# A change to a kernel

A Trainium2 kernel in Tile. Each change is traced through the code before it is run; then its result is given, and at the end why.

## The inputs

From the reference program:

~~~python
D_MODEL = 1024
BATCH = 1
SEQ = 256
DEPTH = 2
MOBA_HEADS = 8
MOBA_HEAD_DIM = 64
MOBA_BLOCK = 256
MOBA_TOPK = 3
MOBA_Q_CHUNK = 32
RET_HEADS = 4
RET_DK = 64
RET_DV = 128
RET_CHUNK = 256
SSD_D_INNER = 512
SSD_HEAD_DIM = 64
SSD_HEADS = SSD_D_INNER // SSD_HEAD_DIM
SSD_GROUPS = 2
SSD_STATE = 128
SSD_CONV = 4
SSD_CHUNK = 256
SSD_XBC = SSD_D_INNER + 2 * SSD_GROUPS * SSD_STATE
SB_HEADS = 8
SB_HEAD_DIM = 64
SB_Q_BLOCK = 128
MOBA_W = MOBA_HEADS * MOBA_HEAD_DIM
RET_W = RET_HEADS * RET_DV
SB_W = SB_HEADS * SB_HEAD_DIM
N_BRANCH = 4
BRANCH_W = 512
IN_SIZES = (MOBA_W, MOBA_W, MOBA_W,
            RET_HEADS * RET_DK, RET_HEADS * RET_DK, RET_W, RET_W,
            SSD_D_INNER, SSD_XBC, SSD_HEADS,
            SB_W, SB_W, SB_W,
            N_BRANCH * D_MODEL)
IN_WIDTH = int(sum(IN_SIZES))
SPLIT_POINTS = tuple(int(p) for p in np.cumsum(IN_SIZES)[:-1])
D_FF = 2816
N_EXPERTS = 8
TOP_K = 2
D_FF_EXPERT = 3584
N_DENSE = (DEPTH + 1) // 2
LN_EPS = 1e-5
~~~

The reference program's inputs, by name, type and shape:

~~~text
x: float32 [1, 256, 1024]
c: float32 [1, 1024]
w_ada: float32 [2, 1024, 6144]
b_ada: float32 [2, 6144]
w_in: float32 [2, 1024, 10248]
conv_w: float32 [2, 4, 1024]
conv_b: float32 [2, 1024]
dt_bias: float32 [2, 8]
a_log: float32 [2, 8]
d_skip: float32 [2, 8]
ssm_norm_g: float32 [2, 512]
ret_gn_g: float32 [2, 512]
ret_gn_b: float32 [2, 512]
w_br: float32 [2, 4, 512, 1024]
w_out: float32 [2, 1024, 1024]
ln1_g: float32 [2, 1024]
ln1_b: float32 [2, 1024]
ln2_g: float32 [2, 1024]
ln2_b: float32 [2, 1024]
ffn_w_gu: float32 [1, 1024, 5632]
ffn_w_down: float32 [1, 2816, 1024]
router_w: float32 [1, 1024, 8]
router_b: float32 [1, 8]
expert_w_gu: float32 [1, 8, 1024, 7168]
expert_w_down: float32 [1, 8, 3584, 1024]
~~~

## The kernel

This version passes the check below. Parts that the changes do not touch are left out, as marked.

~~~python
from contextlib import ExitStack
import numpy as np
import concourse.bass as bass
import concourse.tile as tile
from concourse import mybir
from concourse._compat import with_exitstack
F32 = mybir.dt.float32
F32R = mybir.dt.float32r
I32 = mybir.dt.int32
U32 = mybir.dt.uint32
AF = mybir.ActivationFunctionType
ALU = mybir.AluOpType
AX = mybir.AxisListType
PSUM = bass.MemoryType.PSUM
P = 128
D = 1024
DEPTH = 2
NE = 8
FF = 2816
FE = 3584
# ... lines 21 to 38 left out
C_ID, C_M3, C_NT, C_AL, C_IO, C_NEG, C_DEC, C_END = np.cumsum(
# ... lines 40 to 42 left out
def shape_constants():
# ... lines 44 to 47 left out
    c[:, C_M3:C_M3 + 128] = f >= p
    c[:, C_M3 + 128:C_M3 + 256] = 1.0
    c[:, C_M3 + 256:C_M3 + 384] = f >= p
# ... lines 51 to 63 left out
def pack(inp):
# ... lines 65 to 94 left out
    eg = a["expert_w_gu"][0].reshape(NE, 2, 4, P, 2, FE // 512, 512)
    o["egu"] = cont(eg.transpose(0, 5, 4, 1, 3, 2, 6).reshape(NE, FE // 512, 2, 2, P, 2048))
# ... lines 97 to 124 left out
    o["cst"] = shape_constants()
    return o
@with_exitstack
def trunk(ctx: ExitStack, tc: tile.TileContext, I, out, dbg=None):
# ... lines 129 to 131 left out
    cp = ctx.enter_context(tc.tile_pool(name="cp", bufs=1))
    xp = ctx.enter_context(tc.tile_pool(name="xp", bufs=1))
    hp = ctx.enter_context(tc.tile_pool(name="hp", bufs=1))
    rowp = ctx.enter_context(tc.tile_pool(name="rowp", bufs=1))
# ... lines 136 to 155 left out
    def add_mixer(l):
# ... lines 157 to 177 left out
        weave(start + (4 if l == 0 else 0), *WMX[l], (ada_R(l, 0) if l == 0 else []) + ada_T(l, 1) + ada_R(l, 1))
# ... lines 179 to 201 left out
    def emit_dma(n=1):
        for _ in range(n):
# ... lines 204 to 222 left out
    def emit_into(*pieces):
        i, n = state["dma"], 2048 // len(pieces)
        for j, t in enumerate(pieces):
            nc.sync.dma_start(t, order[i][0][:, j * n:(j + 1) * n])
        raws[i] = pieces
        state["dma"] += 1
# ... lines 229 to 238 left out
    def split_upto(q):
        while state["half"] <= min(q, 2 * len(hls) - 1):
# ... lines 241 to 252 left out
            for j, raw in enumerate(src):
                c = slice(j * n, (j + 1) * n)
                act.activation(hi[:, c], raw, AF.Copy)
                dve.tensor_sub(lo[:, c], raw, hi[:, c].bitcast(F32))
            parts[q0] = (hi, lo)
            if h == 1:
                pop_raw(i)
            state["half"] += 1
    evacs = []
    tasks = []
    def flush():
        for e in evacs[:]:
            i = evacs.index(e)
            if callable(e):
                e = evacs[i] = e()
            if not hasattr(e, "send") or next(e, "end") == "end":
                evacs.pop(i)
    def flush_all():
        while evacs:
            flush()
    def step():
        if tasks:
            try:
                next(tasks[0])
            except StopIteration:
                tasks.pop(0)
    def drain():
        while tasks:
            step()
    def half(fs):
        q = state["done"]
        split_upto(q)
        flush()
        split_upto(q + AHEAD)
        for f in fs(*parts.pop(q)):
            f()
        state["done"] += 1
        step()
    def by_token(fs, end):
        q = state["done"]
        for i in range(4):
            split_upto(q + i)
            flush()
            split_upto(min(q + i + AHEAD, q + HALVES - 1))
            for f in fs(0, i, *parts[q + i]):
                f()
            step()
        end(0)
        for i, h in ((0, 1), (0, 2), (1, 1), (1, 2), (2, 1), (3, 1), (2, 2), (3, 2)):
            for f in fs(h, i, *parts[q + i]):
                f()
            if h == 2:
                parts.pop(q + i)
                state["done"] += 1
                if i < 2:
                    split_upto(q + 4 + i)
                step()
            elif i == 3:
                end(1)
        end(2)
    PART = ((0, 512, 1024), (1, 512, 768), (1, 768, 1024))
    def part_banks():
        return [ps[:, 0:n1 - n0] for ps, (t, n0, n1) in zip((bank(), bank(), xbank()), PART)]
    def mm3(ps, a, b, start, stop, **kw):
        def f():
            pe.matmul(ps, a[0], b[0], start=start, stop=False, **kw)
            pe.matmul(ps, a[0], b[1], start=False, stop=False, **kw)
            pe.matmul(ps, a[1], b[0], start=False, stop=stop, **kw)
        return f
    def sub(pair, *idx):
        return tuple(t[idx] for t in pair)
    def split(hi, lo, src):
        act.activation(hi, src, AF.Copy)
        dve.tensor_sub(lo, src, hi.bitcast(F32))
    A_ = slice(None)
    sm = [cp.tile([P, S_END], F32, name=f"sm{l}") for l in range(DEPTH)]
    crow = rowp.tile([P, D], F32, name="crow", bufs=1)
    nc.sync.dma_start(crow[0:1, :], I["c"])
    nc.scalar.dma_start(sm[0], I["sm"][0])
    cst = cp.tile([P, C_DEC], F32, name="cst")
    rt = cp.tile([P, 72], F32, name="rt")
    x = [xp.tile([P, D], F32, name=f"x{t}") for t in range(2)]
    xT = I["xT"].rearrange("p k t -> p (k t)")
    one = cp.tile([P, 1], F32, name="one")
    pool.memset(one, 1.0)
# ... lines 338 to 343 stand in the diff
    NT = cst[:, C_NT:C_NT + 128]
    NEGO = cst[:, C_NEG:C_NEG + 1].to_broadcast([P, P])
    ALI = cst[:, C_AL:C_AL + 384]
    iota = cst[:, C_IO:C_IO + 257]
    for i in range(2):
        ps = xbank()
        pe.matmul(ps, one[0:1, :].to_broadcast([1, P]), crow[0:1, i * 512:(i + 1) * 512], start=True, stop=True)
        act.activation(crow[:, i * 512:(i + 1) * 512], ps, AF.Silu)
    cact = cp.tile([P, 8], F32, name="cact")
    act.activation(cact, sm[0][:, S_C:S_C + 8], AF.Silu)
    modT = {}
    modrow = {}
    A0, B0 = (cp.tile([P, 8], F32, name=n) for n in ("A0", "B0"))
    def ada_cols(l, part, j):
        def f(raw):
            if j == 0:
                modT[l, part] = cp.tile([P, 2, 8], F32, name=f"mod{l}{part}")
            m = modT[l, part]
            for i in range(2):
                r = raw[:, i * D:(i + 1) * D]
                dve.scalar_tensor_tensor(r, r, 1.0, crow, op0=ALU.mult, op1=ALU.mult, accum_out=m[:, i, j:j + 1])
            bias = sm[l][:, S_BA + 24 * part:S_BA + 24 * part + 16].rearrange("p (i j) -> p i j", i=2)
            if (l, part) == (0, 0):
                dve.scalar_tensor_tensor(A0[:, j:j + 1], m[:, 1, j:j + 1], 1.0, bias[:, 1, j:j + 1], op0=ALU.add, op1=ALU.add)
                dve.tensor_add(B0[:, j:j + 1], m[:, 0, j:j + 1], bias[:, 0, j:j + 1])
                late_lo()
                h32 = rowp.tile([P, 256], F32, name="h32", bufs=2)
                act.activation(h32, x[j // 4][:, (j % 4) * 256:(j % 4 + 1) * 256], AF.Identity, scale=A0[:, j:j + 1],
                               bias=B0[:, j:j + 1])
                act.activation(hT0[0][:, j], h32, AF.Copy)
                los.append((hT0[1][:, j], h32, hT0[0][:, j].bitcast(F32)))
                if j % 4 == 3:
                    late_lo()
            elif j == 7:
                dve.tensor_add(m, m, bias)
        return f
    los = []
    def late_lo():
        while los:
            dve.tensor_sub(*los.pop())
    def ada_row(l, part, i):
        def prep():
            while len(modrow) < 2 * l + part:
                step()
            acc = modrow["acc"] = rowp.tile([P, D], F32, name="acc", bufs=1)
            pool.memset(acc, 0.0)
            o = (3 * part + 2) * D
            nc.gpsimd.dma_start(acc[0:1, :], I["bada"][l:l + 1, o:o + D])
        def f(raw):
            acc = modrow["acc"]
            for k in range(2):
                dve.scalar_tensor_tensor(acc, raw[:, k * D:(k + 1) * D], cact[:, 2 * i + k:2 * i + k + 1], acc,
                                         op0=ALU.mult, op1=ALU.add)
            if i == 3:
                modrow.pop("acc")
                row = row_end(l, part, acc)
                if l == part:
                    tasks.insert(1, row)
                else:
                    state["row"] = row
        if i == 0:
            f.prep = prep
        return f
    def row_end(l, part, acc):
        t = rowp.tile([P, D], F32, name="grow", bufs=2)
        pbs = [xbank() for _ in range(2)]
        for i, pb in enumerate(pbs):
            pe.matmul(pb, ONE, acc[:, i * 512:(i + 1) * 512], start=True, stop=True)
        if l != part:
            yield
        for i, pb in enumerate(pbs):
            act.activation(t[:, i * 512:(i + 1) * 512], pb, AF.Copy, scale=1.0 if part else 0.5)
        modrow[l, part] = t
        yield
    def affine_cols(name, gcol, bcol, sc, sh):
        A = cp.tile([P, 8], F32, name=name + "A")
        B = cp.tile([P, 8], F32, name=name + "B")
        dve.scalar_tensor_tensor(A, sc, 1.0, gcol, op0=ALU.add, op1=ALU.mult)
        dve.scalar_tensor_tensor(B, sc, 1.0, bcol, op0=ALU.add, op1=ALU.mult)
        dve.tensor_add(B, B, sh)
# ... lines 424 to 426 left out
    stats = [cp.tile([P, 2 + t, 6], F32, name=f"lst{t}") for t in range(2)]
    def ln_part(ps, grow, t, n0, n1):
        cs = slice(n0, n1)
        tmp = rowp.tile([P, 512], F32, name="lnt", bufs=2)[:, 0:n1 - n0]
# ... lines 431 to 437 left out
    def ln_stat(t, n=None):
        mv = rowp.tile([P, 5], F32, name="lmv", bufs=2)
# ... lines 440 to 461 left out
    def transposes(t):
        pts = []
        for kh in range(2):
            pts.append(xbank())
            for k in range(4):
                pe.transpose(pts[kh][:, k * 128:(k + 1) * 128],
                             x[t][:, (kh * 4 + k) * 128:(kh * 4 + k + 1) * 128], ident)
        return pts
    def modulate(hT, t, pts, A, B):
        for kh in range(2):
            h32 = rowp.tile([P, 4, 128], F32, name="h32", bufs=2)
            for j in range(4):
                k = 4 * kh + j
                act.activation(h32[:, j], pts[kh][:, j * 128:(j + 1) * 128], AF.Identity, scale=A[:, k:k + 1],
                               bias=B[:, k:k + 1])
            h = sub(hT, A_, slice(4 * kh, 4 * kh + 4), slice(t * 128, t * 128 + 128))
            if t:
                dve.tensor_copy(h[0], h32)
            else:
                act.activation(h[0], h32, AF.Copy)
            dve.tensor_sub(h[1], h32, h[0].bitcast(F32))
    def lnrow(l, i, pool_):
        t = pool_.tile([P, D], F32, name="lnrow", bufs=2)
        nc.gpsimd.dma_start(t, I["lnp"][l, i:i + 1, :].to_broadcast([P, D]))
        return t
    def load_rows():
        nc.gpsimd.dma_start(cst[0:8, C_NT:C_NT + 512], I["lnp"][1].rearrange("i (c n) -> (i c) n", c=2))
    def row_half(ps, i, c):
        r = 2 * i + c
        pe.matmul(ps, ident[0:8, r:r + 1].to_broadcast([8, P]), cst[0:8, C_NT:C_NT + 512], start=True, stop=True)
# ... lines 492 to 496 left out
    def units_N(a, nchunk, evac):
        pss = [bank() for _ in range(2)]
# ... lines 499 to 506 left out
    def mixer(l, hT, mp):
        s = sm[l]
        def a4(dt=F32):
            return mp.tile([P, 1024], dt, name="a4", bufs=9)
        def w3():
            return mp.tile([P, 384], F32, name="w3", bufs=6)
# ... lines 513 to 516 left out
                                         sub(rhs, A_, 4 * kh + k), kh == 0 and k == 0 and f == 0,
                                         4 * kh + k == k1, skip_group_check=True)
                                     for f in range(2) for k in range(4)])
                if evac is not None:
                    evacs.append(lambda h=h: evac(pss[h], h))
        def unit_T(evac, pss=None):
            if pss is None:
                pss = [bank() for _ in range(2)]
                part_T(pss, 0, 7, hT)
            part_T(pss, 1, 7, hT, evac)
        def unit_y(o, evac):
            part_T([bank() for _ in range(2)], 0, 3, o, evac)
        def proj_T(name, pss=None):
            t = a4()
            scale = 0.125 if name in ("bq", "mq", "rq") else 1.0
            def ev(ps, h):
                o = t[:, h * 512:(h + 1) * 512]
                if name in ("sz", "rg"):
                    act.activation(o, ps, AF.Silu)
                elif scale == 1.0 or (name == "rq" and h == 1):
                    dve.tensor_copy(o, ps)
                else:
                    act.activation(o, ps, AF.Copy, scale=scale)
                if h == 1:
                    ready.add(name)
            unit_T(ev, pss)
            return t.rearrange("p (f t) -> p f t", t=256)
        def proj_N(name):
            t = a4()
            def ev(pss):
                act.activation(t[:, 0:512], pss[0], AF.Copy)
                dve.tensor_copy(t[:, 512:1024], pss[1])
                ready.add(name)
            units_N(hT, 2, ev)
            return t.rearrange("p (t f) -> p t f", t=2)
        def obranch():
            return (mp.tile([P, 4, 256], F32R, name="ohi", bufs=3), mp.tile([P, 4, 256], F32R, name="olo", bufs=3))
        def values(o, p, v, ws):
            for j in range(2):
                pe.matmul(o[64 * j:64 * j + 64, :], v[:, 0, 128 * p + 64 * j:128 * p + 64 * j + 64], ws[j][:, 0:256],
                          start=True, stop=False, skip_group_check=True)
            for j in range(2):
                pe.matmul(o[64 * j:64 * j + 64, 128:256], v[:, 1, 128 * p + 64 * j:128 * p + 64 * j + 64],
                          ws[j][:, 256:384], start=False, stop=True, skip_group_check=True)
        def pipeline(stages, n, every):
            for i in range((n - 1) * every + len(stages)):
                for k in reversed(range(len(stages))):
                    if stages[k] is not None and (i - k) % every == 0 and 0 <= (i - k) // every < n:
                        stages[k]((i - k) // every)
                yield
        def head(t, h):
            return t[64 * (h % 2):64 * (h % 2) + 64, h // 2, :]
        T = {}
        ready = set()
        def need(*names):
            while not all(n in ready for n in names):
                yield
        def conv_evac(j):
            def ev(ps, h):
                if j == 0 and h == 0:
                    T["xca"] = [a4().rearrange("p (f t) -> p f t", f=4) for _ in range(2)]
                pad = mp.tile([P, 2, 260], F32, name="pad", bufs=2)
                pool.memset(pad[:, :, 0:3], 0.0)
                act.activation(pad[:, :, 3:259], ps.rearrange("p (f t) -> p f t", f=2), AF.Copy)
                cw = lambda c, i: s[:, S_CW + 4 * c + i:S_CW + 4 * c + i + 1]
                c0 = 4 * j + 2 * h
                acc = T["xca"][j][:, 2 * h:2 * h + 2, :]
                for f in range(2):
                    act.activation(acc[:, f], ps[:, f * 256:(f + 1) * 256], AF.Identity, scale=cw(c0 + f, 3),
                                   bias=s[:, S_CB + c0 + f:S_CB + c0 + f + 1])
                yield 1
                for i in (2, 1, 0):
                    for f in range(2):
                        dve.scalar_tensor_tensor(acc[:, f], pad[:, f, i:i + 256], cw(c0 + f, i), acc[:, f],
                                                 op0=ALU.mult, op1=ALU.add)
                yield 1
                act.activation(acc, acc, AF.Silu)
                if j == 1 and h == 1:
                    ready.add("xbc")
            return ev
# ... lines 597 to 602 stand in the diff
            yield
            ps = xbank()
            for k in range(8):
                mm3(ps[0:8, 0:256], sub(wdt, A_, slice(k * 8, k * 8 + 8)), sub(hT, A_, k), k == 0, k == 7)()
            cum = mp.tile([8, 256], F32, name="cum", bufs=1)
            dve.tensor_copy(cum, ps[0:8, 0:256])
            yield
            ps = xbank()
            for t in range(2):
                pe.transpose(ps[:, t * 8:t * 8 + 8], cum[:, t * 128:t * 128 + 128], ident[0:8, 0:8])
            sp = mp.tile([P, 8, 16], F32, name="sp", bufs=1)
            v2 = lambda t: t.rearrange("p (a b) -> p a b", a=2)
            bc = lambda t: t[:, None, :].to_broadcast([P, 2, 8])
            xx, mx, ee, ss, qq, pp, dt, dta = (sp[:, i, :] for i in range(8))
            dve.tensor_add(v2(xx), v2(ps[:, 0:16]), bc(s[:, S_DTB:S_DTB + 8]))
            dve.tensor_scalar_max(mx, xx, 0.0)
            dve.scalar_tensor_tensor(ee, mx, -2.0, xx, op0=ALU.mult, op1=ALU.add)
            act.activation(ee, ee, AF.Exp)
            ea = mp.tile([P, 8], F32, name="ea", bufs=1)
            act.activation(ea, s[:, S_AL:S_AL + 8], AF.Exp)
            yield
            cbt = []
            for g in range(2):
                ps = xbank()
                pe.matmul(ps[:, 0:256], bcm[:, g, 0:128], bcm[:, 2 + g, :], start=True, stop=True)
                pe.matmul(ps[:, 256:384], bcm[:, g, 128:256], bcm[:, 2 + g, 128:256], start=True, stop=True)
                t = mp.tile([P, 384], F32, name="cbt", bufs=2)
                dve.tensor_mul(t, ps[:, 0:384], mask3)
                cbt.append(t)
            dve.tensor_scalar_add(ss, ee, 2.0)
            dve.reciprocal(ss, ss)
            dve.tensor_mul(ss, ss, ee)
            dve.tensor_mul(qq, ss, ss)
            dve.tensor_scalar_mul(pp, qq, 1.0 / 17.0)
            for d in (15, 13, 11, 9, 7, 5, 3):
                dve.scalar_tensor_tensor(pp, pp, 1.0 / d, qq, op0=ALU.add, op1=ALU.mult)
            dve.scalar_tensor_tensor(pp, pp, 1.0, ss, op0=ALU.add, op1=ALU.mult)
            dve.scalar_tensor_tensor(dt, pp, 2.0, mx, op0=ALU.mult, op1=ALU.add)
            dve.tensor_scalar_mul(ea, ea, -1.0)
            dve.tensor_mul(v2(dta), v2(dt), bc(ea))
            yield
            ps = xbank()
            pe.matmul(ps[0:8, 0:256], dta[:, 0:8], mask3[:, 0:256], start=True, stop=False)
# ... lines 646 to 651 stand in the diff
                for i in range(4):
                    pe.transpose(ps[:, i * 128:(i + 1) * 128], xs_[:, i, t * 128:t * 128 + 128], ident)
                dve.tensor_mul(xdt[:, t].rearrange("p (h d) -> p h d", h=8), ps.rearrange("p (h d) -> p h d", h=8),
                               dt[:, t * 8:t * 8 + 8].unsqueeze(2).to_broadcast([P, 8, 64]))
            yield
            ps = xbank()
            for t in range(2):
                pe.transpose(ps[:, t * 8:t * 8 + 8], cum[:, t * 128:t * 128 + 128], ident[0:8, 0:8])
            cn = mp.tile([P, 16], F32, name="cn", bufs=1)
            dve.tensor_copy(cn, ps[:, 0:16])
            yield
            y = a4().rearrange("p (f t) -> p f t", f=4)
# ... lines 664 to 670 stand in the diff
                dve.tensor_scalar(e[:, 0:256], ps[:, 0:256], cn[:, h:h + 1], 0.0, op0=ALU.subtract, op1=ALU.min)
                dve.tensor_scalar(e[:, 256:384], ps[:, 128:256], cn[:, 8 + h:9 + h], 0.0,
                                  op0=ALU.subtract, op1=ALU.min)
                act.activation(e, e, AF.Exp)
                pool.tensor_tensor(e, e, cbt[h // 4], op=ALU.mult)
            def out_(h):
                if h % 2:
                    bs[h] = xbank()[:, 0:256]
                    values(bs[h], h // 2, xdt, (es.pop(h - 1), es.pop(h)))
            def skip(h):
                if h % 2:
                    q = h // 2
                    dve.scalar_tensor_tensor(y[:, q], xs_[:, q, :], s[:, S_DS + q:S_DS + q + 1], bs.pop(h),
                                             op0=ALU.mult, op1=ALU.add)
            yield from pipeline((rows, decay, None, out_, skip), 8, 1)
            T["y"] = y
        def ssd_end():
            yield from need("sz")
            y = T["y"]
            yf = y.rearrange("p f t -> p (f t)")
            dve.tensor_mul(yf, yf, T["sz"].rearrange("p f t -> p (f t)"))
            ysq = a4().rearrange("p (f t) -> p f t", f=4)
            act.activation(ysq, y, AF.Square)
            yield
            yield
            ps = xbank()
            for t in range(2):
                for g in range(2):
                    for j in range(2):
                        pe.matmul(ps[:, 2 * t + g:2 * t + g + 1], ysq[:, 2 * g + j, t * 128:t * 128 + 128], one,
                                  start=(j == 0), stop=(j == 1))
            rr = mp.tile([P, 4], F32, name="rr", bufs=1)
            dve.tensor_scalar(rr, ps[:, 0:4], 1.0 / 256.0, LN_EPS, op0=ALU.mult, op1=ALU.add)
            pool.tensor_tensor(rr, rr, nhalf[:, 0:4], op=ALU.pow)
            yield
            yield
            ps = xbank()
            for t in range(2):
                for g in range(2):
                    pe.matmul(ps[:, g * 256 + t * 128:g * 256 + t * 128 + 128],
                              rr[:, 2 * t + g:2 * t + g + 1].to_broadcast([P, P]), ident, start=True, stop=True)
            for i in range(4):
                dve.scalar_tensor_tensor(y[:, i], y[:, i], s[:, S_NG + i:S_NG + i + 1],
                                         ps[:, (i // 2) * 256:(i // 2) * 256 + 256], op0=ALU.mult, op1=ALU.mult)
            tap("oc", y)
            T["o", 2] = obranch()
            split(T["o", 2][0], T["o", 2][1], y)
            ready.add(("o", 2))
            yield
        def sb_task():
            yield from need("bq", "bk", "bv")
            bq, bk, bv = T["bq"], T["bk"], T["bv"]
            o = T["o", 3] = obranch()
            zz, ww, LL = {}, {}, {}
            def strict(t):
                dg = t.rearrange("p (b t) -> p b t", b=3)[:, 0::2, :]
                pool.affine_select(out=dg, in_=dg, pattern=[[0, 2], [1, 128]], base=0, channel_multiplier=-1,
                                   compare_op=ALU.is_gt, fill=0.0)
            def scores(p):
                zz[p] = [xbank()[:, 0:384] for _ in range(2)]
                for j in range(2):
                    qh, kh = head(bq, 2 * p + j), head(bk, 2 * p + j)
                    pe.matmul(zz[p][j][:, 0:256], kh[:, 0:128], qh, start=True, stop=True)
                for j in range(2):
                    qh, kh = head(bq, 2 * p + j), head(bk, 2 * p + j)
                    pe.matmul(zz[p][j][:, 256:384], kh[:, 128:256], qh[:, 128:256], start=False, stop=True,
                              skip_group_check=True)
            def soft(p):
                LL[p] = []
                for z in zz[p]:
                    m, L = w3(), w3()
                    dve.tensor_scalar_max(m, z, 0.0)
                    dve.scalar_tensor_tensor(L, m, -2.0, z, op0=ALU.mult, op1=ALU.add)
                    LL[p].append((m, L))
                for m, L in LL[p]:
                    act.activation(L, L, AF.Exp)
                    act.activation(L, L, AF.Ln, bias=1.0)
            def plus(p):
                for m, L in LL[p]:
                    pool.tensor_tensor(L, L, m, op=ALU.add)
# ... lines 751 to 767 left out
            def end(p):
                split(o[0][:, p], o[1][:, p], zz.pop(p)[0][:, 0:256])
# ... lines 770 to 772 left out
        def moba_task():
# ... lines 774 to 777 left out
            def scores(p):
                ps_[p] = [xbank() for _ in range(2)]
# ... lines 780 to 784 left out
            def most(p):
                tt[p] = []
                for j, sc in enumerate(ps_.pop(p)):
                    t, m = w3(), mp.tile([P, 6], F32, name="mst", bufs=4)
# ... lines 789 to 802 left out
            def turn(p):
                ps_[p] = [xbank() for _ in range(2)]
                for pt, (t, m) in zip(ps_[p], tt.pop(p)):
                    for j in range(3):
                        pe.transpose(pt[:, j * 128:(j + 1) * 128], t[:, j * 128:(j + 1) * 128], ident)
            def keep(p):
                tt[p] = [w3() for _ in range(2)]
                for i, (w, pt) in enumerate(zip(tt[p], ps_.pop(p))):
                    if i:
                        dve.tensor_copy(w, pt[:, 0:384])
                    else:
                        act.activation(w, pt[:, 0:384], AF.Copy)
# ... lines 815 to 817 left out
            def end(p):
                split(o[0][:, p], o[1][:, p], ps_.pop(p))
# ... lines 820 to 822 left out
        def ret_task():
# ... lines 824 to 826 left out
            rst = mp.tile([P, 8, 6], F32, name="rst", bufs=1)
            rmv = mp.tile([P, 8, 4], F32, name="rmv", bufs=1)
            ww, ps_ = {}, {}
            def scores(p):
                ps_[p] = [xbank() for _ in range(2)]
                ww[p] = []
                for j in range(2):
                    h = 2 * p + j
                    w = w3()
                    nc.gpsimd.dma_start(w, I["cst"][:, C_DEC + 384 * h:C_DEC + 384 * h + 384])
# ... lines 837 to 845 left out
            def out_(p):
                ps_[p] = [xbank() for _ in range(2)]
# ... lines 848 to 872 left out
            def turn(p):
                ps_[p] = xbank()
                for j in range(2):
                    for t in range(2):
                        pe.transpose(ps_[p][:, j * 256 + t * 128:j * 256 + t * 128 + 128], xn[:, 2 * p + j, t], ident)
            def gain(p):
                ob = obs[p] = mp.tile([P, 2, 260], F32, name="pad", bufs=2)[:, :, 0:256]
# ... lines 880 to 885 left out
            def end(p):
                split(o[0][:, 2 * p:2 * p + 2], o[1][:, 2 * p:2 * p + 2], obs.pop(p))
# ... lines 888 to 892 left out
        if l == 0:
            for nm in ("xbc0", "xbc1", "bq"):
                early[nm] = [xbank() if nm == "bq" else bank() for _ in range(2)]
# ... lines 896 to 910 left out
        def gates(n, c):
            sg = []
            def ev(pg, h):
                q = mp.tile([P, 512], F32, name="sg", bufs=4)
# ... lines 915 to 918 left out
        def branch(i, n, c, sg):
            def ev(py, h):
# ... lines 921 to 926 left out
                if i == 3:
                    yield 1
                    k = 4 * c + 2 * h
                    split(mT[0][:, k:k + 2], mT[1][:, k:k + 2], m.rearrange("p (f t) -> p f t", f=2))
# ... lines 931 to 956 left out
    def ffn(hT, fp, nxt):
        nf = FF // P
        hh = (fp.tile([P, nf, 256], F32R, name="fhi"), fp.tile([P, nf, 256], F32R, name="flo"))
        for f2 in range(nf // 2):
            pss = [bank() for _ in range(2)]
            for kh in range(2):
                for h in range(2):
# ... lines 964 to 968 left out
                    def ev(ps=pss[h], f=2 * f2 + h):
                        g = fp.tile([P, 256], F32, name="fg", bufs=3)
# ... lines 971 to 973 left out
                        split(hh[0][:, f], hh[1][:, f], g)
# ... lines 975 to 991 left out
    def hidden(mp):
        return tuple(mp.tile([P, 4, P], F32R, name=n, bufs=2) for n in ("ehi", "elo"))
    RA = cp.tile([P, 8, NE], F32, name="RA")
    rb = cp.tile([P, NE], F32, name="rb")
    NS = cp.tile([P, NE], F32, name="NS")
    lgt = cp.tile([P, 2, NE], F32, name="lgt")
    def route_cols(A, B):
        w = rt[:, 0:64].rearrange("p (k e) -> p k e", k=8)
        u = rowp.tile([P, 2, 8, NE], F32, name="h32", bufs=2)
        su = cp.tile([P, 2, NE], F32, name="su")
        dve.tensor_mul(RA, w, A.unsqueeze(2).to_broadcast([P, 8, NE]))
        dve.tensor_mul(u[:, 0], w, B.unsqueeze(2).to_broadcast([P, 8, NE]))
# ... lines 1004 to 1007 left out
        ps = xbank()
# ... lines 1009 to 1011 left out
    def route_last(pss, grow):
# ... lines 1013 to 1015 left out
        def evac(t):
            xt = R["xt"] = rowp.tile([P, D], F32, name=("crow", "acc")[t], bufs=1)
            for c, pt in enumerate(R.pop("pts")):
                act.activation(xt[:, c * 512:(c + 1) * 512], pt, AF.Copy)
# ... lines 1020 to 1037 left out
        def end(part):
# ... lines 1039 to 1048 left out
            act.activation(xs[0][0], x[0], AF.Copy)
# ... lines 1050 to 1054 left out
            act.activation(xs[1][0], x[1], AF.Copy)
# ... lines 1056 to 1059 left out
            gr = [rowp.tile([P, 512], F32, name="lnt", bufs=2) for _ in range(2)]
            for row, ps in zip(gr, gp):
                act.activation(row, ps, AF.Copy)
            state["rows"] = gr, bp
        return end
    def moe(l, mp, Acol, Bcol):
        emit_into(rowp.tile([P, D], F32, name="grow", bufs=2),
                  mp.tile([P, 2, 512], F32R, name="yy").rearrange("p a b -> p (a b)").bitcast(F32))
        r = mp.tile([P, 9, 16], F32, name="rt_")
        _, top, o1, o2, comb, msk, pos1, sc, sc2 = (r[:, i, :].rearrange("p (t e) -> p t e", t=2) for i in range(9))
# ... lines 1070 to 1072 left out
        emit_into(*(rowp.tile([P, D], F32, name=n, bufs=1) for n in ("crow", "acc")))
        ix = mp.tile([P, 2, 8], U32, name="ix")
# ... lines 1075 to 1077 left out
        for j, o in enumerate((o1, o2)):
            dve.tensor_tensor(o, iota[:, None, 0:8].to_broadcast([P, 2, 8]), sc[:, :, j:j + 1].to_broadcast([P, 2, 8]),
# ... lines 1080 to 1082 left out
        ps = xbank()
# ... lines 1084 to 1088 left out
        def gather(e0, base):
            dsp = mp.tile([P, 2, 2, P], F32R, name="dsp", bufs=2)
            for t in range(2):
                dve.tensor_tensor(dsp[:, t], iota[:, None, base + 1:base + 1 + P].to_broadcast([P, 2, P]),
                                  pos1[:, t, e0:e0 + 2].unsqueeze(2).to_broadcast([P, 2, P]), op=ALU.is_equal)
            gh = [(mp.tile([P, 8, P], F32R, name="ghi", bufs=3), mp.tile([P, 8, P], F32R, name="glo", bufs=3))
# ... lines 1095 to 1099 left out
            for k2 in range(4):
# ... lines 1101 to 1110 left out
                h32 = rowp.tile([P, 2, 2, P], F32, name="h32", bufs=2)
                for kk in range(2):
                    k = 2 * k2 + kk
                    src = ps[:, kk * 256:kk * 256 + 256].rearrange("p (j s) -> p j s", j=2)
                    act.activation(h32[:, :, kk], src, AF.Identity, scale=Acol[:, k:k + 1], bias=Bcol[:, k:k + 1])
                for j in range(2):
                    o = sub(gh[j], A_, slice(2 * k2, 2 * k2 + 2))
                    dve.tensor_copy(o[0], h32[:, j])
                    dve.tensor_sub(o[1], h32[:, j], o[0].bitcast(F32))
# ... lines 1120 to 1124 left out
            for j in range(2):
                pt = xbank()
                for t in range(2):
                    pe.transpose(pt[:, t * P:(t + 1) * P], dsp[:, t, j].bitcast(F32), ident)
# ... lines 1129 to 1131 left out
                q = mp.tile([P, 256], F32R, name="sct", bufs=3)
                act.activation(q, pt[:, 0:256], AF.Copy)
                w = mp.tile([P, 1], F32, name="cs", bufs=4)
# ... lines 1135 to 1137 left out
        def late():
# ... lines 1139 to 1144 left out
            dve.tensor_mul(comb, o1, w1.to_broadcast([P, 2, 8]))
            dve.tensor_mul(o2, o2, w2.to_broadcast([P, 2, 8]))
# ... lines 1147 to 1153 left out
            cnt = mp.tile([P, 12], F32, name="cnt")
# ... lines 1155 to 1159 left out
        def residual():
# ... lines 1161 to 1167 left out
            br = [rowp.tile([P, 512], F32, name="lnt", bufs=2) for _ in range(2)]
            for c in range(2):
                cs = slice(c * 512, (c + 1) * 512)
                act.activation(br[c], bp[c], AF.Copy)
# ... lines 1172 to 1175 left out
        cnti = mp.tile([P, 2], I32, name="cnti")
        def scatter(pd, q, cs):
            y32 = []
            for c in range(2):
                y32.append(rowp.tile([P, 512], F32, name="lnt", bufs=2))
                dve.scalar_tensor_tensor(y32[c], pd[c], cs, modrow[l, 1][:, c * 512:(c + 1) * 512], op0=ALU.mult, op1=ALU.mult)
            for c in range(2):
                yy = mp.tile([P, 2, 512], F32R, name="yy")
                split(yy[:, 0], yy[:, 1], y32[c])
# ... lines 1185 to 1193 left out
        def turn(hid, g, n):
            for _ in range(n):
                yield
            pt = xbank()
            for k in range(4):
                pe.transpose(pt[:, k * P:(k + 1) * P], g[:, k * P:(k + 1) * P], ident)
            split(hid[0], hid[1], pt.rearrange("p (k t) -> p k t", k=4))
        def gate_up(e, f):
            gh, j = G[e][0], 0
            g = mp.tile([P, 512], F32, name="eg", bufs=1)
            hid = hidden(mp)
# ... lines 1205 to 1224 left out
        def last_rows():
            for i in (2, 3):
                t = rowp.tile([P, D], F32, name=("crow", "acc")[i % 2], bufs=1)
                for c in range(2):
                    act.activation(t[:, c * 512:(c + 1) * 512], row_half(xbank(), i, c), AF.Copy)
                    yield
                rows.append(t)
        def down_last(pd, f, hid, q, cs):
# ... lines 1233 to 1237 left out
            y32 = [rowp.tile([P, 512], F32, name="lnt", bufs=2) for _ in range(2)]
# ... lines 1239 to 1246 left out
            def scale(c):
                act.activation(Z[0][c], Z[0][c], AF.Copy, scale=mv0[:, 3:4])
# ... lines 1249 to 1255 left out
            sums = [bank() for _ in range(2)]
            for c in range(2):
                pe.matmul(sums[c], q[:, P:2 * P].bitcast(F32), y32[c], start=True, stop=False)
                pe.matmul(sums[c], ident, yacc[1][:, CL[c]], start=False, stop=True)
                dve.bn_stats(stats[1][:, c], sums[c])
                if c == 0:
                    center(yacc[0][:, CL[0]], mv0, 0, 0)
                    scale(0)
            mv1 = ln_stat(1, 2)
            center(yacc[0][:, CL[1]], mv0, 0, 1)
            scale(1)
            for c in range(2):
                center(sums[c], mv1, 1, c)
            for c in range(2):
                dve.scalar_tensor_tensor(Z[1][c], Z[1][c], mv1[:, 3:4], b[:, CL[c]], op0=ALU.mult, op1=ALU.add)
            for t, c in OUTS:
                nc.sync.dma_start(out[t * P:(t + 1) * P, c * 512:(c + 1) * 512], Z[t][c])
            for c in range(2):
                act.activation(yacc[1][:, CL[c]], sums[c], AF.Copy)
        def all_experts(base):
            first = gather(0, base)
            for v in first:
                if v == "first":
                    break
            if base == 0:
                tasks.extend((late(), residual()))
            tasks.append(first)
            nf = FE // 512
            prev, pd = None, None
            def finish(prev):
                nonlocal pd
                e, f, hid = prev
                if f == 0:
                    pd = [xbank() for c in range(2)]
                if e == NE - 1 and f == nf - 1:
                    down_last(pd, f, hid, G[e][1], G[e][2])
                    return
                down(pd, f, hid)
                if f == nf - 1:
                    tasks.append(scatter(pd, G[e][1], G[e][2]))
            for e in range(NE):
                for f in range(nf):
                    if base == 0 and (e, f) == (NE - 2, 3):
                        tasks.append(last_rows())
                    if f == 1 and e % 2 == 1 and e + 1 < NE:
                        tasks.append(gather(e + 1, base))
                    hid = gate_up(e, f)
                    if prev is not None:
                        finish(prev)
                    prev = (e, f, hid)
            flush_all()
            drain()
            finish(prev)
        all_experts(0)
        if OVERFLOW:
            most = nc.values_load(cnti[0:1, 0:1], min_val=0, max_val=256)
            with tc.If(most > CAP):
                del order[:]
                add_experts()
                del hls[:]
                hls.extend(range(len(order)))
                state.update(dma=0, half=0, done=0, raw=0)
                emit_dma(RAW + RAW2)
                all_experts(CAP)
    build_order()
    aside[1] = [(x[0], xT[:, 0:D])]
    aside[5] = [(x[1], xT[:, D:2 * D])]
    aside[14] = [(cst, I["cst"][:, 0:C_DEC])]
    aside[24] = [(sm[1], I["sm"][1]), (rt, I["rt"])] + [(x[t], I["x"][t * P:(t + 1) * P, :]) for t in range(2)]
    emit_dma(RAW)
    hT = hT0 = new_hT()
    for l in range(DEPTH):
        s = sm[l]
        def after_ffn():
            return affine_cols(f"c{l}", s[:, S_L2G:S_L2G + 8], s[:, S_L2B:S_L2B + 8],
                               modT[l + 1, 0][:, 1], modT[l + 1, 0][:, 0])
        with tc.tile_pool(name=f"mix{l}", bufs=1, reuse_waits="tile") as mp:
            mT, A, B = mixer(l, hT, mp)
        with tc.tile_pool(name=f"ff{l}", bufs=1, reuse_waits="tile") as fp:
            if l == 1:
                state.update(st2=fp, ring=0)
                n = state["experts"] - state["dma"]
                emit_dma(n)
                emit_into(*(h.rearrange("p k t -> p (k t)").bitcast(F32) for _ in range(2) for h in hidden(fp)))
                emit_dma(RAW2 - n)
                load_rows()
                emit_into(*(fp.tile([P, 8, P], F32R, name=n, bufs=3).rearrange("p k t -> p (k t)").bitcast(F32)
                            for n in ("ghi", "glo")))
            project(l, mT, (A, B))
            hT = state.pop("hT", None)
            if l == 0:
                ln_affine(lnrow(l, 0, fp), lnrow(l, 1, fp))
                for t in range(2):
                    tap(f"x1_{l}_{t}", x[t])
                ffn(hT, fp, after_ffn)
                hT = state.pop("hT")
                ln_affine(lnrow(l, 2, fp), lnrow(l, 3, fp))
                for t in range(2):
                    tap(f"x2_{l}_{t}", x[t])
            else:
                moe(l, fp, A, B)
PLAN = ("bq", "bk", "bv", "mq", "mk", "mv", "rq", "rv", "rg", "sz")
BRANCHES = (3, 0, 1, 2)
PRE = 4
WMX = (13, 2), (12, 2)
WFF = 2, 2
OUTS = ((0, 0), (1, 0), (0, 1), (1, 1))
OVERFLOW = True
_INS = ["x", "xT", "c", "adaT", "adaR", "bada", "win", "wbr", "wout", "fgu", "fdn", "egu", "edn", "sm", "rt", "lnp", "cst"]
def kernel(**inputs):
    import concourse.bacc as _bacc
    from concourse.bass_utils import run_bass_kernel_spmd as _run
    packed = pack(inputs)
    nc = _bacc.Bacc("TRN2", target_bir_lowering=False, num_devices=1)
    arrays, args = {}, {}
    for name in _INS:
        a = packed[name]
        arrays[f"in_{name}_dram"] = a
        args[name] = nc.dram_tensor(f"in_{name}_dram", a.shape, mybir.dt.from_np(a.dtype), kind="ExternalInput").ap()
    out = nc.dram_tensor("out_0_dram", (256, D), F32, kind="ExternalOutput").ap()
    with tile.TileContext(nc) as tc:
        trunk(tc, args, out)
    r = _run(nc, [arrays], core_ids=[0])
    return r.results[0]["out_0_dram"].reshape(1, 256, D)
~~~

## The check

Each version is built for the chip and then run in the instruction-level simulator with its race detector on. The run must end, and the outputs must be finite and agree with the reference within bounds. A version can fail by a data race, a semaphore race, a deadlock, NaN or inf, wrong values, a read of memory that it has not written, or a refusal by the build. The simulator fills memory that was never written with NaN and refuses most reads of bytes that still belong to an earlier tile. Tile gives a tile its slot at its first write; tiles of one tag take their slots in the order in which the code first writes them, while other ready work may be reordered; a deadlock over slots is found when the kernel is built. The race detector takes semaphore waits and drains, with what follows from them, as order. Queue order serves between TensorE's matmuls and transposes, except in the row-tile case below; on another engine it does not order a compute instruction's write after an earlier compute instruction's read, whatever the distance. It also counts as data races, when nothing orders them, two engines on one PSUM bank and 32-partition quadrant, reads included; two matmuls from different row tiles of one tiling mode into one bank and quadrant; and two Pool instructions in which different Q7 cores both read or both write the same 16 partitions, the cores being counted from each operand's start partition. A wait on an engine's compute instruction covers its earlier compute instructions. Most reads of SBUF or PSUM bytes last written under another tensor's name are refused, padding included.

## Change 1, to the kernel above

~~~diff
--- before.py
+++ after.py
@@ -338,6 +338,9 @@
     nhalf = cp.tile([P, 16], F32, name="nhalf")
     pool.memset(nhalf, -0.5)
     ident = cst[:, C_ID:C_ID + 128]
+    pick = cp.tile([40, 8], F32R, name="pick")
+    act.activation(pick, ident[0:40, 0:8], AF.Copy)
+    act.activation(pick[32:40], ident[32:40, 32:40], AF.Copy)
     mask3 = cst[:, C_M3:C_M3 + 384]
     U = cst[:, C_M3:C_M3 + 128]
     ONE = one.to_broadcast([P, P])
@@ -597,6 +600,8 @@
         def ssd_task():
             yield from need("xbc")
             xs_, bcm = T["xca"]
+            two = mp.tile([40, 256], F32R, name="two", bufs=1)
+            pool.memset(two, 0.0)
             wdt = (mp.tile([P, 64], F32R, name="wdth"), mp.tile([P, 64], F32R, name="wdtl"))
             split(wdt[0], wdt[1], s[:, S_SDT:S_SDT + 64])
             act.preload_act_table_set("natural_log_exp_and_others")
@@ -646,6 +651,8 @@
             pe.matmul(ps[0:8, 128:256], dta[:, 8:16], U, start=False, stop=True)
             cum = mp.tile([8, 256], F32, name="cum", bufs=1)
             dve.tensor_copy(cum, ps[0:8, 0:256])
+            act.activation(two[0:8], cum, AF.Copy)
+            dve.tensor_sub(two[32:40], cum, two[0:8].bitcast(F32))
             xdt = a4().rearrange("p (t f) -> p t f", t=2)
             for t in range(2):
                 ps = xbank()
@@ -664,7 +671,7 @@
             es, bs = {}, {}
             def rows(h):
                 ps = bs[h] = xbank()
-                pe.matmul(ps[:, 0:256], ident[0:8, h:h + 1].to_broadcast([8, P]), cum, start=True, stop=True)
+                pe.matmul(ps[:, 0:256], pick[:, h:h + 1].to_broadcast([40, P]), two, start=True, stop=True)
             def decay(h):
                 ps = bs.pop(h)
                 e = es[h] = w3()
~~~

### Trace

1. Diff, in order.
 - Hunk 1, the setup part of `trunk`: new tile `pick`, [40, 8] F32R in `cp` (32 bytes a partition), with two ScalarE copies from `ident`, a view of `cst`.
 - Hunk 2, `ssd_task`: new tile `two`, [40, 256] F32R in `mp`, bufs=1 (1 KiB a partition), with a Pool memset to 0.
 - Hunk 3: ScalarE writes `two[0:8]` from `cum`; VectorE writes `two[32:40]`.
 - Hunk 4: the matmul in `rows(h)` changes from K=8 F32 to K=40 F32R, into the same `xbank()` bank.

2. What is `pick` meant to hold? The first copy puts `ident[0:40, 0:8]` in place: rows 0–7 the 8x8 identity, rows 8–39 zeros. The second puts `ident[32:40, 32:40]` into rows 32–39, again an identity. For h=0, column 0 has ones at rows 0 and 32; for h=3, at rows 3 and 35; for h=7, at rows 7 and 39. The selection is as intended, provided `ident` holds data.

3. Contents of `two`. The memset covers all 40 partitions, so rows 8–31 stay zero. Rows 0–7 take the rounded `cum`, and rows 32–39 take `cum - two[0:8]`. The matmul gives hi[h] + lo[h] in each of the 128 output partitions, over 256 columns of one bank (1 KiB of 2 KiB). The weights are exactly 1.0 or 0.0. Shapes agree: stationary [40, 128], moving [40, 256], output [128, 256].

4. Could stale data or NaN enter through rows 8–31 of `two`? Its memset is traced before both partial writes, and all three go to a tile under the name `two`. The overlaps between Pool, ScalarE and VectorE are tracked write-after-write. The reads in `rows` come later in the trace. This closes.

5. Are the operands legal? `dve.tensor_sub(two[32:40], cum, two[0:8].bitcast(F32))` has both SBUF inputs starting at partition 0, one quadrant, so the two-quadrant hang condition of the Trainium skill's VectorE page is not met. The output starts at 32, a quadrant edge. The ScalarE write `pick[32:40]` also starts at 32. The Pool memset starts at partition 0 and touches cores 0 to 2, each on its own partitions. Whether a memset into F32R or a zero-step F32R stationary operand meets a builder rule, the Trainium skill does not say; nothing printed refuses either.

6. The second `cum` (bufs=1) is still read by the two later transposes into `cn`. The new reads by ScalarE and VectorE follow `dve.tensor_copy(cum, ps[0:8, 0:256])` and depend on it. No later `cum` allocation follows in this task, so no slot cycle arises from it.

7. Who writes `ident` before `pick` reads it? `ident = cst[:, C_ID:C_ID + 128]`, and `cst = cp.tile([P, C_DEC], F32, name="cst")` only makes the tile. Between that and the new copies the code creates `rt`, `x` and `one`, memsets `one`, creates `nhalf` and memsets it. The DMAs before it are `crow[0:1, :]` and `sm[0]`. None writes `cst`.

8. Where is the load? Near the end of `trunk`: `build_order()`, then `aside[14] = [(cst, I["cst"][:, 0:C_DEC])]`, then `emit_dma(RAW)`. The list entry for `cst` does not exist until that point, long after the `pick` copies are issued. Could an earlier call emit it? `emit_dma` is only defined above, and the printed setup between has no call to it.

9. Did the old setup avoid reading `cst` here? `mask3`, `U`, `NT`, `NEGO`, `ALI` and `iota` are views. The early matmul uses `one[0:1, :].to_broadcast([1, P])` and `crow`, and the Silu copies use `crow` and `sm[0]`. The first reads of `cst` were all in code run after `emit_dma(RAW)`. The new activation is thus the first read and precedes every write.

10. Can the scheduler put the load first? Tile takes its dependencies from access history in code order. At the copy there is no writer to depend on; the later DMA becomes a write after a read and must follow it. The slot itself is given at first write, which has not occurred. So `ident[0:40, 0:8]` is read before any byte of `cst` exists.

11. Weighing: steps 2 to 6 leave the hi/lo arithmetic sound. Step 10 is certain on every schedule and is met in the first instructions; NaN in `pick` or in the output would be only its consequence. The forecast is a failure by a read of never-written memory, at `act.activation(pick, ident[0:40, 0:8], AF.Copy)`.

Verdict before the run: it reads memory that it has not written, or goes out of bounds (chance of passing: 3 in 100).

### Result

The version was refused by the build.

~~~text
AssertionError: memset: ap has dtype dt.float32r, which MEMSET cannot write (the compiler back end fails NEFF generation with NCC_IXCG864, an ISA check); memset a float32 bitcast of the access pattern instead, ap.bitcast(dt.float32), which fills it with the constant's float32 bits (a float32r matmul truncates the low 12 mantissa bits of whatever the tile holds)
  line 518, in part_T: half(lambda hi, lo: [mm3(pss[h][:, f * 256:(f + 1) * 256],
  line 290, in half: step()
  line 276, in step: next(tasks[0])
  line 604, in ssd_task: pool.memset(two, 0.0)
~~~

## Trying a fix

The message refuses `pool.memset(two, 0.0)`, line 604 of `ssd_task`: change 1 makes `two` in F32R, a dtype that MEMSET cannot write. Step 5 had left this open. A repair can clear the same bytes through a float32 view; zero has the same bits either way. The printed memsets of `one`, `nhalf`, `acc` and `pad` go to F32 tiles and need no change.

The build stopped before the fault of steps 7 to 10 could show: the `pick` copies read `ident` before `aside[14]` loads `cst`. They have to move behind that load. Directly before the write of `two[0:8]` will do, since `ssd_task` has by then used `ident` in the transposes of the first `cum`. The tile stays in `cp`, and each layer refills it.

~~~diff
--- before.py
+++ after.py
@@ -340,6 +340,4 @@
     ident = cst[:, C_ID:C_ID + 128]
     pick = cp.tile([40, 8], F32R, name="pick")
-    act.activation(pick, ident[0:40, 0:8], AF.Copy)
-    act.activation(pick[32:40], ident[32:40, 32:40], AF.Copy)
     mask3 = cst[:, C_M3:C_M3 + 384]
     U = cst[:, C_M3:C_M3 + 128]
@@ -602,5 +600,5 @@
             xs_, bcm = T["xca"]
             two = mp.tile([40, 256], F32R, name="two", bufs=1)
-            pool.memset(two, 0.0)
+            pool.memset(two.bitcast(F32), 0.0)
             wdt = (mp.tile([P, 64], F32R, name="wdth"), mp.tile([P, 64], F32R, name="wdtl"))
             split(wdt[0], wdt[1], s[:, S_SDT:S_SDT + 64])
@@ -652,4 +650,6 @@
             cum = mp.tile([8, 256], F32, name="cum", bufs=1)
             dve.tensor_copy(cum, ps[0:8, 0:256])
+            act.activation(pick, ident[0:40, 0:8], AF.Copy)
+            act.activation(pick[32:40], ident[32:40, 32:40], AF.Copy)
             act.activation(two[0:8], cum, AF.Copy)
             dve.tensor_sub(two[32:40], cum, two[0:8].bitcast(F32))
~~~

The memset now has an F32 destination, and both copies into `pick` follow the load of `cst`, so neither a refused dtype nor an unwritten source should remain. The second layer writes `pick` again after the first layer's matmuls, a dependency that Tile tracks. Open risks are the 1 KiB of `two` in the mixer pool, whose room is not printed, and a rule against a broadcast F32R stationary operand. A pass is likely. Chance of passing: 77 in 100.

The patched version was refused by the build.

~~~text
ValueError: Not enough space for pool "mix0" with 87.625 kb per partition, max_allocated=0 in MemoryType.SB. There was 87.46875 kb per partition left
  Pool allocated at kernel.py:1339
  line 1384, in kernel: trunk(tc, args, out)
~~~

### A second try, on top of the first

The first fault is gone: the build gets past the memset. Space, a second fault that the refused memset hid, now shows. Pool `mix0` needs 87.625 KiB a partition and 87.46875 are left, 160 bytes short. Change 1 added 1 KiB there by `two`, and 32 bytes to `cp` by `pick`.

A repair has to place `two` without a slot of its own. The tag `pad` has two slots of 2 x 260 x 4 = 2080 bytes. `conv_evac` is through with them once `need("xbc")` ends, and the `gain` of `ret_task` takes them within another task. `step` runs only `tasks[0]` to its end, so the two tasks are not interleaved in code order. `pick` moves into `mp` as well, so that `cp` does not grow under the later pools, whose room is not printed.

~~~diff
--- before.py
+++ after.py
@@ -339,5 +339,4 @@
     pool.memset(nhalf, -0.5)
     ident = cst[:, C_ID:C_ID + 128]
-    pick = cp.tile([40, 8], F32R, name="pick")
     mask3 = cst[:, C_M3:C_M3 + 384]
     U = cst[:, C_M3:C_M3 + 128]
@@ -599,5 +598,5 @@
             yield from need("xbc")
             xs_, bcm = T["xca"]
-            two = mp.tile([40, 256], F32R, name="two", bufs=1)
+            two = mp.tile([P, 256], F32R, name="pad", bufs=2)[0:40]
             pool.memset(two.bitcast(F32), 0.0)
             wdt = (mp.tile([P, 64], F32R, name="wdth"), mp.tile([P, 64], F32R, name="wdtl"))
@@ -650,4 +649,5 @@
             cum = mp.tile([8, 256], F32, name="cum", bufs=1)
             dve.tensor_copy(cum, ps[0:8, 0:256])
+            pick = mp.tile([40, 8], F32R, name="pick", bufs=1)
             act.activation(pick, ident[0:40, 0:8], AF.Copy)
             act.activation(pick[32:40], ident[32:40, 32:40], AF.Copy)
~~~

The pool falls to 86.625 KiB plus 32 bytes for `pick`, and 87.5 are left once `cp` gives its 32 back, so it fits. All 40 partitions and 256 columns that the matmul reads are written under the new tile. The new risk is a wait over `pad` slots, but no other `pad` is taken in code order while `two` is in use. The broadcast F32R stationary operand and its accuracy remain untested. Chance of passing: 82 in 100.

The patched version passed the check.

The run confirms that the build accepts the float32 view, the shared `pad` slot and the K=40 F32R matmul, with outputs in bounds; the patched version was not run on a chip. The patch cures the faults and keeps the hi/lo change. `two` gives up a slot of its own, so `pad` tiles and `two` may wait for each other. No run tested the moves of the `pick` copies or tile alone. The second try's claim that no other `pad` tile is taken while `two` is in use rests in part on left-out lines; the run met no conflict. Its "has to place `two` without a slot of its own" is too strict: any saving of at least 160 bytes among the open pools would also have met this refusal.

## Why change 1 failed

The deciding rule comes from the message: MEMSET writes no float32r access pattern, and `two` hands over its own dtype. Before the change the printed memsets wrote F32 tiles, and the printed F32R tiles were filled by copies, subtractions, a comparison (`dsp`) or DMA through `bitcast(F32)`, so the rule was never met. Rows 8 to 31 keep their zeros; `pick` is zero there too, so the K=40 matmul needs only finite values, written under this tile's own name, in those rows of `two`.

The second rule is about space: the tags of a pool, each with its slots, have to fit together in the bytes that the pools already open leave in a partition. The kernel before the change fitted by less than the one new slot of 1 KiB. A tile placed under an existing tag that is at least as large adds nothing to the total.

On a chip. The build refuses this version, so no program exists and nothing reaches a chip.

The trace in hindsight. Step 5 went wrong. It raised the question of "a memset into F32R" and closed it with "nothing printed refuses either", so silence was taken as permission. The printed code gave a warning: every memset shown goes to an F32 tile, and `two` would be the first F32R target.

Step 1 counted the 1 KiB of `two`, but no later step asked whether the mixer pool had room for it. The room left for the pool cannot be summed from the printed lines alone, so this belonged among the open risks. The first run could not show it, since the assertion came before the pool was placed.

Step 11 ranked the early read of `cst` as met first. Both refusals came from the build, before the simulator could run; the first traceback shows that tracing had passed both `pick` copies without objection.

Steps 7 to 10 still describe a likely further fault, which no run showed: the `pick` copies are traced before `aside[14]` loads `cst`. The patched version does not have it, because both copies stand in `ssd_task` after the transposes that already use `ident`. Steps 2 and 3 hold on the one-hot rows and the hi/lo sum.

To carry over. When a change gives a memset a float32r tile, check whether that instruction can write the dtype before checking values and order. When it adds a tile to a pool, ask next whether the pool has room, or whether an idle tag can hold it. What the build refuses outranks a fault that only a later stage would meet.
